# A change to a kernel

A Trainium2 kernel in raw Bass. Each change is traced through the code before it is run; then its result is given, and at the end why.

## The inputs

From the reference program:

~~~python
D_MODEL = 2048
BATCH = 1
SEQ = 512
DEPTH = 1
CHUNK = 64
Q_BLOCK = 128
SB_HEADS = 8
SB_HEAD_DIM = 128
SB_WIDTH = SB_HEADS * SB_HEAD_DIM
SA_HEADS = 8
SA_HEAD_DIM = 128
SA_WIDTH = SA_HEADS * SA_HEAD_DIM
IDX_HEADS = 16
IDX_DIM = 64
TOPK_MAX = 256
RMS_EPS = 1e-6
IN_WIDTH = 4 * SB_WIDTH + 4 * SA_WIDTH + IDX_HEADS * IDX_DIM + IDX_DIM + IDX_HEADS + 2 * D_MODEL
kernel_name = "hybrid_stickbreak_dsa_gated_block"
_drawn_inputs = setup_inputs
def setup_inputs(seed: int = 0) -> dict:
    key = jax.random.key(seed)
    ks = jax.random.split(key, 7)
    x = jax.random.normal(ks[0], (BATCH, SEQ, D_MODEL), jnp.float32)
    norm_gain = 1.0 + 0.01 * jax.random.normal(ks[1], (DEPTH, D_MODEL), jnp.float32)
    w_in = jax.random.normal(ks[2], (DEPTH, D_MODEL, IN_WIDTH), jnp.float32) * D_MODEL ** -0.5
    w_branch_sb = jax.random.normal(ks[3], (DEPTH, SB_WIDTH, D_MODEL), jnp.float32) * SB_WIDTH ** -0.5
    w_branch_sa = jax.random.normal(ks[4], (DEPTH, SA_WIDTH, D_MODEL), jnp.float32) * SA_WIDTH ** -0.5
    w_out = jax.random.normal(ks[5], (DEPTH, D_MODEL, D_MODEL), jnp.float32) * D_MODEL ** -0.5
    final_norm_gain = 1.0 + 0.01 * jax.random.normal(ks[6], (D_MODEL,), jnp.float32)
    return {"x": x, "norm_gain": norm_gain, "w_in": w_in, "w_branch_sb": w_branch_sb,
            "w_branch_sa": w_branch_sa, "w_out": w_out, "final_norm_gain": final_norm_gain}
def setup_inputs(seed=0):
    import zlib
    import numpy as np
    out = dict(_drawn_inputs(seed))
    spreads = {}
    factors = {'norm_gain': 3.462, 'final_norm_gain': 5.574}
    for name, (base, spread) in spreads.items():
        noise = np.random.default_rng([zlib.crc32(name.encode()), seed]).standard_normal(out[name].shape)
        drawn = base * np.exp(spread * noise) if base else spread * noise
        out[name] = __import__('jax').numpy.asarray(drawn.astype(out[name].dtype))
    for name, factor in factors.items():
        out[name] = (out[name] * factor).astype(out[name].dtype)
    return out
~~~

## The kernel

This version passes the check below. Parts that the changes do not touch are left out, as marked.

~~~python
from contextlib import ExitStack
import concourse.bass as bass
from concourse import mybir
D_MODEL, SEQ = 2048, 512
HEADS, HD = 8, 128
IDX_HEADS, IDX_DIM = 16, 64
TOPK = min(256, SEQ // 4)
EPS = 1e-6
P = 128
QT = SEQ // P
KT = D_MODEL // P
CW = 512
NS = KT // 2
RING = 4
LEAD = 2
BIG = 1e30
HIDDEN, TAKEN = -3.0e38, -3.4e38
COL_SB = 0
COL_QIX = 8 * HEADS * HD
COL_KIX = COL_QIX + IDX_HEADS * IDX_DIM
KW = IDX_DIM + IDX_HEADS
COL_GATE = COL_KIX + KW
C_QIX, C_SB, C_SA, C_GATE, C_BRANCH, C_OUT, C_END = 0, 2, 10, 18, 26, 30, 34
# ... lines 24 to 29 left out
TRI = sum(WK)
SMALL = 1024
def build(nc, x, norm_gain, w_in, w_branch_sb, w_branch_sa, w_out, final_gain, out):
    F, R, I = mybir.dt.float32, mybir.dt.float32r, mybir.dt.int32
    ALU, ACT, AX = mybir.AluOpType, mybir.ActivationFunctionType, mybir.AxisListType
    ds = bass.ds
    place = {}
    def at(name, shape, dt, offset):
        return nc.alloc_sbuf_tensor_at(name, [P] + shape, dt, offset=offset)
    top = [(nc.sbuf_base + 31) // 32 * 32]
    def region(name, size):
        place[name] = top[0]
        top[0] += size
        return place[name]
    TILE = 4 * SEQ
# ... lines 45 to 50 left out
    work = region("work", 11 * TILE + 2 * 4 * TRI)
# ... lines 52 to 56 left out
    u_hi = at("u_hi", [KT, SEQ], R, place["u_hi"])
    u_lo = at("u_lo", [KT, SEQ], R, place["u_lo"])
    hres = at("hres", [QT, D_MODEL], F, place["u_hi"])
    area = at("area", [32, SEQ], F, place["area"])
    area_r = at("area_r", [32, SEQ], R, place["area"])
    xs = at("xs", [QT, D_MODEL], F, place["area"])
    stage = at("stage", [2, 2, CW], F, place["stage"])
    w_hi = at("w_hi", [RING, 2, CW], R, place["w_hi"])
    w_lo = at("w_lo", [RING, 2, CW], R, place["w_lo"])
# ... lines 66 to 70 left out
    w2 = work + 6 * TILE + 8 * TRI
    full = at("full", [2, SEQ], F, w2)
    eb = at("eb", [2, SEQ], F, w2 + 2 * TILE)
    og = at("og", [SEQ], F, w2 + 4 * TILE)
    ixw = at("ixw", [KT, KW], F, work + 6 * TILE)
    ixw_hi = at("ixw_hi", [KT, KW], R, work + 6 * TILE + 4 * KT * KW)
    ixw_lo = at("ixw_lo", [KT, KW], R, work + 6 * TILE + 8 * KT * KW)
# ... lines 78 to 83 stand in the diff
    relu = at("relu", [2, SEQ], F, work + 8 * TILE)
    score = at("score", [2, SEQ], F, work + 10 * TILE)
    dist_i = at("dist_i", [TRI], I, work + 3 * TILE)
    o_first = at("o_first", [4, SEQ], F, w2)
    o_in = at("o_in", [8, SEQ], F, work)
    mix = at("mix", [QT, SEQ], F, work + 8 * TILE)
    mix_sa = at("mix_sa", [SEQ], F, work + 12 * TILE)
# ... lines 91 to 96 left out
    far = at("far", [TRI], F, place["far"])
    ident = at("ident", [P], F, place["const"])
    big_ident = at("big_ident", [P], R, place["const"] + 4 * P)
    neg_tri = at("neg_tri", [P], R, place["const"] + 8 * P)
    neg_one = at("neg_one", [P], R, place["const"] + 12 * P)
    before = at("before", [P], F, place["const"] + 16 * P)
# ... lines 103 to 111 left out
    wix = small("wix", [QT, IDX_HEADS])
    gain = small("gain", [KT])
    top8 = small("top8", [8])
    ss, var, root, rinv, tmp, rstd = [small(n, [QT]) for n in ("ss", "var", "root", "rinv", "tmp", "rstd")]
    nmax, psum_p, pinv = [small(n, [QT]) for n in ("nmax", "psum_p", "pinv")]
    slope = small("slope", [HEADS])
    ssq = small("ssq", [QT, 4])
    early = small("early", [QT])
# ... lines 120 to 151 stand in the diff
    z_done, e_step, e_ready, sp_step, sp_ready = sem("z_done"), sem("e_step"), sem("e_ready"), sem("sp_step"), sem("sp_ready")
    sp_hi, sp_lo, c_done = sem("sp_hi"), sem("sp_lo"), sem("c_done")
    w_full, w_low, av_done = sem("w_full"), sem("w_low"), sem("av_done")
    gate_exp, silu_step, o_ready, o_stored = sem("gate_exp"), sem("silu_step"), sem("o_ready"), sem("o_stored")
    lg_ready, max_ready, p_exp, inv_ready, p_ready = sem("lg_ready"), sem("max_ready"), sem("p_exp"), sem("inv_ready"), sem("p_ready")
    pt_done, pt_hi = sem("pt_done"), sem("pt_hi")
    sigmoid_ready = sem("sigmoid_ready")
    o_loaded = [sem(f"o_loaded{i}") for i in range(4)]
    o_first_hi, o_hi, o_lo = sem("o_first_hi"), sem("o_hi"), sem("o_lo")
    branch_sa_done, attn_free, mix_ready, mix_hi, mix_lo = (
        sem("branch_sa_done"), sem("attn_free"), sem("mix_ready"), sem("mix_hi"), sem("mix_lo"))
    res_loaded, fgain_loaded, h_ready, sq_done, y_stored = (
        sem("res_loaded"), sem("fgain_loaded"), sem("h_ready"), sem("sq_done"), sem("y_stored"))
    y_ready = [sem(f"y_ready{i}") for i in range(4)]
    Y_CUTS = (0, 768, 1280, 1536, D_MODEL)
    def y_part(i, part):
        return hg_last[:, i, :] if part == 3 else hres[:, i, Y_CUTS[part]:Y_CUTS[part + 1]]
    early_step, fin_step = sem("early_step"), sem("fin_step")
    hg_ready, last_done = sem("hg_ready"), sem("last_done")
    SCALE = float(HD) ** -0.5
    HALVES = (slice(0, IDX_DIM), slice(IDX_DIM, P))
    def returned(t):
        return o_first[:, t, :] if t < 4 else o_in[:, (t - 4) % 8, :]
    def bank_done(eng, c, e, strips=NS, done=proj_done, m=None):
        if e < 3:
            eng.wait_ge(done, (c if m is None else m) * 3 + (e + 1))
        else:
            eng.wait_ge(strip_used, c * NS + strips)
    SA_LOOPS = ((0, 4), (4, 6), (6, HEADS))
    V_LOOP = 4
    block = nc.Block()
# ... lines 183 to 199 stand in the diff
                               else source(s)[:, :, col:col + CW])
            def rows(w):
# ... lines 202 to 209 stand in the diff
                load_chunk(c, rows(win), c * CW + (COL_GATE - C_GATE * CW))
            with sp.Fori(C_BRANCH, C_OUT) as c:
                load_chunk(c, branch_rows, c * CW - C_BRANCH * CW)
            with sp.Fori(C_OUT, C_END) as c:
                load_chunk(c, rows(wout), c * CW - C_OUT * CW)
            for i in range(QT):
                for part in (0, 1):
                    cols = slice(Y_CUTS[part], Y_CUTS[part + 1])
                    sp.wait_ge(y_ready[part], i + 1)
                    sp.dma_start(out_rows[i][:, cols], hres[:, i, cols]).then_inc(y_stored, 16)
            sp.wait_ge(y_stored, 16 * 4 * QT)
        @block.gpsimd
        def _(pool):
            g = nc.gpsimd
            g.memset(ident[:, :], 0.0).then_inc(consts, 1)
# ... lines 225 to 227 left out
            pool.wait_ge(consts, 4)
            g.affine_select(out=ident[:, :], in_=ident[:, :], compare_op=ALU.not_equal, fill=1.0,
                            base=0, pattern=[[-1, P]], channel_multiplier=1).then_inc(masks, 1)
            g.affine_select(out=before[:, :], in_=before[:, :], compare_op=ALU.is_gt, fill=0.0,
# ... lines 232 to 238 stand in the diff
            pool.wait_ge(consts, 5)
            pool.nop(nofuse=True).then_inc(og_free, 1)
            def store_head(hh):
                pool.wait_ge(o_ready, hh + 1)
# ... lines 243 to 258 left out
            pool.wait_ge(strip_used, NS * C_OUT)
# ... lines 260 to 263 left out
        def _(act):
            A = nc.scalar.activation
            def split_hi(c, s):
                act.wait_ge(strip_loaded[s % 2], c * (16 * NS // 2) + 16 * (s // 2 + 1))
                if not (isinstance(c, int) and NS * c + s < RING):
                    act.wait_ge(strip_used, c * NS + (s - RING + 1))
                A(w_hi[:, s % RING, :, :], stage[:, s % 2, :, :], ACT.Copy).then_inc(strip_hi, 1)
            def chunk(c, steps=()):
                for s in range(NS):
                    split_hi(c, s + LEAD)
                    if s < len(steps) and steps[s]:
                        steps[s]()
            def apart():
                act.nop(nofuse=True)
            def evacuate(c, dst):
                for e in range(4):
                    bank_done(act, c, e)
                    apart()
                    A(dst(e), proj[e][:, :], ACT.Copy).then_inc(proj_free, 1)
            def evacuate_rows(c, dst):
                for i in range(QT):
                    bank_done(act, c, i)
# ... lines 286 to 343 stand in the diff
                        A(area_r[rows_, 16 + 8 * c + 2 * e + par, :], proj[e][rows_, :],
                          ACT.Copy).then_inc(qix_hi_ready, 1)
            def relu_step(qi, s):
                def f():
                    for h in (2 * s, 2 * s + 1):
                        n = IDX_HEADS * (qi - 1) + h
                        act.wait_ge(dots_done, n + 1)
                        if n >= 2:
                            act.wait_ge(relu_used, n - 1)
                        A(relu[:, n % 2, 0:WQ[qi]], attn[h % 4][:, 0:WQ[qi]], ACT.Relu).then_inc(relu_ready, 1)
# ... lines 354 to 366 left out
            def stage_qk(hh, q_slot, k_slot):
                def f():
                    act.wait_ge(strip_used, hh * NS + (NS * C_SA - NS + 3))
                    apart()
                    A(qh[:, :], area[:, ds(q_slot, 1), :], ACT.Copy, scale=SCALE).then_inc(qk_hi, 1)
                    A(kh[:, :], area[:, ds(k_slot, 1), :], ACT.Copy).then_inc(qk_hi, 1)
# ... lines 373 to 433 left out
            def sa_steps(n, slot):
# ... lines 435 to 440 left out
                def turned_high(i):
                    if i == 0:
                        act.wait_ge(pt_done, n * 4 + 4)
                    A(x_hi[:, OK[i]:OK[i] + WK[i]], attn[i][:, 0:WK[i]], ACT.Copy).then_inc(pt_hi, 1)
# ... lines 445 to 464 left out
                def f():
                    for t in ts:
                        if t % 4 == 0:
                            act.wait_ge(o_loaded[t // 4], 16)
                        if t == 4:
                            act.wait_ge(strip_used, NS * C_BRANCH)
                        A(u_hi[:, t, :], returned(t), ACT.Copy).then_inc(o_hi, 1)
                return f
            def sigmoid_steps(c):
                def f(e):
                    def g():
                        t = area[:, 8 * (c - C_BRANCH) + 2 * e:8 * (c - C_BRANCH) + 2 * e + 2, :] \
                            if isinstance(c, int) else area[:, ds(c * 8 + (2 * e - 8 * C_BRANCH), 2), :]
                        A(t, t, ACT.Sigmoid).then_inc(sigmoid_ready, 1)
                    return g
# ... lines 480 to 515 left out
            for i in range(QT):
# ... lines 517 to 524 left out
                for part in (2, 3):
                    cols = slice(Y_CUTS[part], Y_CUTS[part + 1])
# ... lines 527 to 529 left out
        def _(dve):
            V = nc.vector
            def split_lo(c, s):
                dve.wait_ge(strip_hi, c * NS + (s + 1))
                V.tensor_tensor(w_lo[:, s % RING, :, :], stage[:, s % 2, :, :],
                                w_hi[:, s % RING, :, :].bitcast(F), ALU.subtract).then_inc(strip_lo, 1)
            def chunk(c, steps=()):
                for s in range(NS):
                    split_lo(c, s + LEAD)
                    if s < len(steps) and steps[s]:
                        steps[s]()
            def rsqrt(cols, k, first, between=()):
                between = list(between)
                def step(ins):
                    ins.then_inc(norm_step, 1)
                    if between:
                        between.pop(0)()
                v_, r_, t_, y_, s_ = (t[:, cols] for t in (var, root, tmp, rinv, ss))
                step(V.tensor_scalar(v_, s_, 1.0 / D_MODEL, EPS, ALU.mult, ALU.add))
                dve.wait_ge(rooted, k)
                step(V.reciprocal(y_, r_))
                dve.wait_ge(norm_step, first + 2)
                step(V.tensor_tensor(t_, y_, y_, ALU.mult))
                dve.wait_ge(norm_step, first + 3)
                step(V.tensor_tensor(t_, t_, v_, ALU.mult))
                dve.wait_ge(norm_step, first + 4)
                step(V.tensor_scalar(t_, t_, -0.5, 1.5, ALU.mult, ALU.add))
                dve.wait_ge(norm_step, first + 5)
                step(V.tensor_tensor(rstd[:, cols], y_, t_, ALU.mult))
            V.memset(blank[:, :].bitcast(F), 0.0).then_inc(blank_ready, 1)
            for h in range(HEADS):
                V.memset(slope[:, h:h + 1], -(2.0 ** (-8.0 * (h + 1) / HEADS)))
            dve.wait_ge(masks, 3)
# ... lines 563 to 622 stand in the diff
                        h = 16 + 8 * c + 2 * e + par
                        m = V.tensor_tensor(area_r[HALVES[1 - par], h, :], proj[e][rows_, :],
                                            area_r[rows_, h, :].bitcast(F), ALU.subtract)
                    m.then_inc(proj_free, 1)
            def score_step(qi, s):
                w = WQ[qi]
                acc = score[:, qi % 2, 0:w]
                for h in (2 * s, 2 * s + 1):
                    n = IDX_HEADS * (qi - 1) + h
# ... lines 632 to 638 stand in the diff
                        dve.wait_ge(relu_used, n)
                        V.scalar_tensor_tensor(acc, relu[:, n % 2, 0:w], wix[:, qi, h:h + 1], acc,
                                               ALU.mult, ALU.add).then_inc(relu_used, 1)
                if s == NS - 1:
                    dve.wait_ge(relu_used, IDX_HEADS * qi)
# ... lines 644 to 646 left out
            def pick_round(qi, r):
# ... lines 648 to 654 left out
                if r == ROUNDS - 1:
                    dve.wait_ge(pick_step, base + 2)
                    V.tensor_scalar(acc, acc, TAKEN, BIG, ALU.not_equal, ALU.mult).then_inc(pick_step, 1)
                    dve.wait_ge(pick_step, base + 3)
                    t = far[:, OQ[qi]:OQ[qi] + w]
                    V.tensor_tensor(t, t, acc, ALU.add).then_inc(far_ready, 1)
# ... lines 661 to 663 left out
                    def f():
                        if qi >= 2:
                            for r in range(ROUNDS // NS):
                                pick_round(qi - 1, ROUNDS // NS * s + r)
                        if qi < QT:
                            score_step(qi, s)
# ... lines 670 to 674 left out
                def f():
                    dve.wait_ge(qk_hi, hh * 2 + 2)
                    V.scalar_tensor_tensor(ql[:, :], area[:, ds(q_slot, 1), :], SCALE, qh[:, :].bitcast(F),
                                           ALU.mult, ALU.subtract).then_inc(qk_lo, 1)
                    V.tensor_tensor(kl[:, :], area[:, ds(k_slot, 1), :], kh[:, :].bitcast(F),
                                    ALU.subtract).then_inc(qk_lo, 1)
# ... lines 681 to 738 left out
            def sa_steps(n, slot):
# ... lines 740 to 754 left out
                def turned_low(i):
                    dve.wait_ge(pt_hi, n * 4 + i + 1)
                    V.tensor_tensor(x_lo[:, OK[i]:OK[i] + WK[i]], attn[i][:, 0:WK[i]],
                                    x_hi[:, OK[i]:OK[i] + WK[i]].bitcast(F), ALU.subtract).then_inc(w_low, 1)
# ... lines 759 to 782 left out
                def f():
                    for t in ts:
                        dve.wait_ge(o_hi, t - 3)
                        V.tensor_tensor(u_lo[:, t, :], returned(t), u_hi[:, t, :].bitcast(F),
                                        ALU.subtract).then_inc(o_lo, 1)
# ... lines 788 to 794 left out
                def f():
                    for e in range(4):
                        bank_done(dve, c, e, strips=NS // 2)
                        dve.wait_ge(sigmoid_ready, m * 4 + e + 1)
                        V.tensor_tensor(mix[:, e, :], proj[e][:, :], area[:, slot_of(c, e, 0), :],
                                        ALU.mult).then_inc(proj_free, 1)
# ... lines 801 to 831 left out
            def residual(c, tiles=range(QT), done=bank_done):
# ... lines 833 to 838 left out
                for i in tiles:
                    t = hres[:, i, sl]
                    dve.wait_ge(sq_done, m * 4 + i + 1)
                    V.tensor_tensor(t, t, fgain[:, sl], ALU.mult).then_inc(hg_ready, 1)
# ... lines 843 to 851 left out
            for s in range(SHARED, NS):
                t = 2 * (s - SHARED)
                dve.wait_ge(strip_hi, NS * C_LAST + s + 1)
                V.tensor_tensor(last_lo[:, t:t + 2, :], stage[:, s % 2, :, :],
                                last_hi[:, t:t + 2, :].bitcast(F), ALU.subtract).then_inc(strip_lo, 1)
# ... lines 857 to 861 left out
            V.tensor_scalar(early[:, :], ss[:, :], 1.0 / D_MODEL, EPS, ALU.mult, ALU.add).then_inc(early_step, 1)
            for i in range(QT):
                t = hres[:, i, CW * m:D_MODEL]
                dve.wait_ge(last_done, i + 1)
                V.tensor_tensor(t, proj[i][:, :], t, ALU.add).then_inc(h_ready, 1)
                dve.wait_ge(h_ready, 4 * m + i + 1)
                V.tensor_tensor(hg_last[:, i, :], t, fgain[:, CW * m:D_MODEL], ALU.mult).then_inc(hg_ready, 1)
                v_, r_, t_, y_ = (a[:, i:i + 1] for a in (var, root, tmp, rinv))
                dve.wait_ge(early_step, QT + 1)
# ... lines 871 to 877 stand in the diff
                dve.wait_ge(fin_step, 5 * i + 3)
                V.tensor_scalar(t_, t_, -0.5, 1.5, ALU.mult, ALU.add).then_inc(fin_step, 1)
                dve.wait_ge(fin_step, 5 * i + 4)
                V.tensor_tensor(rstd[:, i:i + 1], y_, t_, ALU.mult).then_inc(fin_step, 1)
                dve.wait_ge(fin_step, 5 * i + 5)
                dve.wait_ge(hg_ready, 4 * m + i + 1)
                for part in (0, 1):
                    t = hres[:, i, Y_CUTS[part]:Y_CUTS[part + 1]]
                    V.tensor_scalar(t, t, rstd[:, i:i + 1], None, ALU.mult).then_inc(y_ready[part], 1)
        @block.tensor
        def _(pe):
            def mm3(out_, a_hi, a_lo, b_hi, b_lo, start, stop, free=False):
                nc.tensor.matmul(out_, a_hi, b_hi, start=start, stop=False, skip_group_check=free)
                nc.tensor.matmul(out_, a_hi, b_lo, start=False, stop=False, skip_group_check=free)
                return nc.tensor.matmul(out_, a_lo, b_hi, start=False, stop=stop, skip_group_check=free)
            def strip(c, s, first, last, tokens=None, banks=proj, free_of=None, done=proj_done,
                      ready=None):
                pe.wait_ge(strip_lo, c * NS + (s + 1))
                if ready:
                    ready(2 * s + 1)
                for e in range(4):
                    for j in range(2):
# ... lines 900 to 903 left out
                        cols = slice(P * e, P * e + P)
# ... lines 905 to 916 left out
                m.then_inc(strip_used, 1)
            def chunk(c, steps=(), tokens=None, ready=None):
                def bank_free(e):
                    if tokens == "mixed" and not isinstance(c, int):
                        pe.wait_ge(h_ready, c * 4 + (e - 3 - 4 * C_OUT))
                    elif not (isinstance(c, int) and c == 0):
                        pe.wait_ge(proj_free, c * 4 + (e - 3))
                for s in range(NS):
# ... lines 925 to 942 stand in the diff
                            t == 0, t == KT - 1)
                if ts[-1] == KT - 1:
                    m.then_inc(kw_done, 1)
            def keep_busy(n):
                for _ in range(n):
                    nc.tensor.matmul(proj[3][:, :], blank[:, 0:P], blank[:, :], start=True, stop=True)
            pe.wait_ge(blank_ready, 1)
            keep_busy(4)
# ... lines 951 to 992 stand in the diff
                        q = area_r[:, 16 + h, P * qi:P * qi + P]
                        o_ = attn[h % 4][:, 0:WQ[qi]]
                        nc.tensor.matmul(o_, q, kix_lo[:, 0:WQ[qi]], start=True, stop=False)
                        nc.tensor.matmul(o_, q, kix_hi[:, 0:WQ[qi]], start=False, stop=True).then_inc(dots_done, 1)
                return f
            for c in range(C_SB, C_SB + 4):
# ... lines 999 to 1060 left out
            def branch_chunk(c):
# ... lines 1062 to 1069 left out
                ready = (lambda t: pe.wait_ge(o_lo, t + 1)) if isinstance(c, int) else None
                for s in range(NS):
# ... lines 1072 to 1074 left out
                    else:
                        strip(c, s, s == h, s == NS - 1, banks=attn, free_of=sa_free, done=branch_sa_done,
                              ready=ready)
# ... lines 1078 to 1086 left out
            for i in range(QT):
                for t in range(2 * SHARED, KT):
                    if i == 0 and t % 2 == 0:
                        pe.wait_ge(strip_lo, NS * C_LAST + t // 2 + 1)
                    cols = slice(P * i, P * i + P)
# ... lines 1092 to 1110 left out
~~~

## The check

Each version is built for the chip and then run in the instruction-level simulator with its race detector on. The run must end, and the outputs must be finite and agree with the reference within bounds. A version can fail by a data race, a semaphore race, a deadlock, NaN or inf, wrong values, a read of memory that it has not written, or a refusal by the build. The simulator fills memory that was never written with NaN and refuses most reads of bytes that still belong to an earlier tile. The race detector takes semaphore waits and drains, with what follows from them, as order. Queue order serves between TensorE's matmuls and transposes, except in the row-tile case below; on another engine it does not order a compute instruction's write after an earlier compute instruction's read, whatever the distance. It also counts as data races, when nothing orders them, two engines on one PSUM bank and 32-partition quadrant, reads included; two matmuls from different row tiles of one tiling mode into one bank and quadrant; and two Pool instructions in which different Q7 cores both read or both write the same 16 partitions, the cores being counted from each operand's start partition. A wait on an engine's compute instruction covers its earlier compute instructions. Most reads of SBUF or PSUM bytes last written under another tensor's name are refused, padding included.

## Change 1, to the kernel above

~~~diff
--- before.py
+++ after.py
@@ -78,6 +78,8 @@
     junk = at("junk", [D_MODEL], F, place["u_lo"] + 12 * TILE)
     gain_rows = at("gain_rows", [P], F, place["late"])
     blank = at("blank", [CW], R, place["late"] + 4 * P)
+    rstd_row = at("rstd_row", [SEQ], F, place["late"] + 4 * P + 4 * CW)
+    rstd_cols = at("rstd_cols", [QT, P], F, work + 14 * TILE)
     kix_hi = at("kix_hi", [SEQ], R, work)
     kix_lo = at("kix_lo", [SEQ], R, work + TILE)
     kw_t = at("kw_t", [SEQ], F, work + 2 * TILE)
@@ -120,32 +122,41 @@
     proj = [nc.alloc_psum_tensor(f"proj{i}", [P, CW], F) for i in range(4)]
     attn = [nc.alloc_psum_tensor(f"attn{i}", [P, CW], F) for i in range(4)]
     kw_bank = attn[3]
-    def unit(kp, late):
-        return 2 * kp + late
-    UNITS = KT
-    FIRST_TURNED = {0: 1, 2: 2, 1: 3, 3: 4}
-    UNIT_BANK = [attn[j] for j in (0, 1, 3, 2)] + [attn[(j - 4) % 3] for j in range(4, UNITS)]
-    BEFORE_IT = {4: 0, 5: 1, 6: 3}
+    TURN_BANKS = 3
+    HEAD_START = 4
+    KEYS_FROM = 4
+    def turn_bank(k):
+        return attn[k % TURN_BANKS]
+    def keys_slot(p):
+        return KEYS_FROM + p // 2
+    def raw_u(k):
+        return xs[:, :, P * k:P * k + P]
+    def by_tile(ap):
+        return ap.rearrange("p (i t) -> p i t", i=QT)
     o_dram = nc.dram_tensor("o_scratch", (2 * HEADS, P, SEQ), F, kind="Internal").ap()
     win = w_in[0].rearrange("(t p) e -> p t e", p=P)
     wsb = w_branch_sb[0].rearrange("(t p) e -> p t e", p=P)
     wsa = w_branch_sa[0].rearrange("(t p) e -> p t e", p=P)
     wout = w_out[0].rearrange("(t p) e -> p t e", p=P)
-    x_rows = x[0].rearrange("(i p) d -> i p d", p=P)
+    x_cols = x[0].rearrange("(i p) d -> p i d", p=P)
     out_rows = out[0].rearrange("(i p) d -> i p d", p=P)
     def sem(name):
         return nc.alloc_semaphore(name)
     strip_loaded = [sem("strip_loaded0"), sem("strip_loaded1")]
     strip_hi, strip_lo, strip_used = sem("strip_hi"), sem("strip_lo"), sem("strip_used")
     proj_done, proj_free = sem("proj_done"), sem("proj_free")
-    x_loaded = [sem(f"x_loaded{i}") for i in range(QT)]
+    x_loaded = [sem(f"x_loaded{p}") for p in range(NS)]
     gain_loaded, ixw_loaded, consts, masks = sem("gain_loaded"), sem("ixw_loaded"), sem("consts"), sem("masks")
-    sumsq, norm_step, rooted, xn_ready = sem("sumsq"), sem("norm_step"), sem("rooted"), sem("xn_ready")
+    sumsq, norm_step, rooted = sem("sumsq"), sem("norm_step"), sem("rooted")
+    cols_ready, cols_turned, row_ready = sem("cols_ready"), sem("cols_turned"), sem("row_ready")
+    first_hi, first_lo = sem("first_hi"), sem("first_lo")
+    raw_ready, raw_scaled, un_hi_ready, un_lo_ready = (
+        sem("raw_ready"), sem("raw_scaled"), sem("un_hi_ready"), sem("un_lo_ready"))
     gain_turned, gain_ready, blank_ready = sem("gain_turned"), sem("gain_ready"), sem("blank_ready")
     xt_done, u_hi_ready, u_lo_ready = sem("xt_done"), sem("u_hi_ready"), sem("u_lo_ready")
-    ixw_hi_ready, ixw_lo_ready, kw_done, kw_copied = sem("ixw_hi_ready"), sem("ixw_lo_ready"), sem("kw_done"), sem("kw_copied")
+    ixw_hi_ready, ixw_lo_ready, kw_done, kw_scaled = sem("ixw_hi_ready"), sem("ixw_lo_ready"), sem("kw_done"), sem("kw_scaled")
     kix_hi_ready, kix_lo_ready = sem("kix_hi_ready"), sem("kix_lo_ready")
-    wix_turned, wix_ready, dist_ready, far_ready = sem("wix_turned"), sem("wix_ready"), sem("dist_ready"), sem("far_ready")
+    wix_turned, wix_step, wix_ready, dist_ready, far_ready = sem("wix_turned"), sem("wix_step"), sem("wix_ready"), sem("dist_ready"), sem("far_ready")
     qix_hi_ready = sem("qix_hi_ready")
     dots_done, relu_ready, relu_used, pick_step = sem("dots_done"), sem("relu_ready"), sem("relu_used"), sem("pick_step")
     og_free, qk_hi, qk_lo, v_hi, v_lo = sem("og_free"), sem("qk_hi"), sem("qk_lo"), sem("v_hi"), sem("v_lo")
@@ -183,17 +194,13 @@
     with block:
         @block.sync
         def _(sp):
-            for i in range(QT):
-                sp.dma_start(xs[:, i, :], x_rows[i]).then_inc(x_loaded[i], 16)
-                if i == 0:
-                    sp.dma_start(gain_rows[0:KT, :], norm_gain[0].rearrange("(t p) -> t p", p=P)
-                                 ).then_inc(gain_loaded, 16)
+            def load_x(p):
+                sp.dma_start(xs[:, :, 2 * P * p:2 * P * p + 2 * P], x_cols[:, :, 2 * P * p:2 * P * p + 2 * P]
+                             ).then_inc(x_loaded[p], 16)
             def load_strip(c, s, src):
                 if not (isinstance(c, int) and NS * c + s < 2):
                     sp.wait_ge(strip_lo, c * NS + (s - 1))
                 sp.dma_start(stage[:, s % 2, :, :], src).then_inc(strip_loaded[s % 2], 16)
-                if isinstance(c, int) and NS * c + s == 1:
-                    sp.dma_start(ixw[:, :, :], win[:, :, COL_KIX:COL_KIX + KW]).then_inc(ixw_loaded, 16)
             def load_chunk(c, source, col):
                 for s in range(NS):
                     load_strip(c, s, source(s)[:, :, ds(col, CW)] if not isinstance(col, int)
@@ -202,8 +209,21 @@
                 return lambda s: w[:, 2 * s:2 * s + 2, :]
             def branch_rows(s):
                 return (wsb if s < NS // 2 else wsa)[:, 2 * (s % (NS // 2)):2 * (s % (NS // 2)) + 2, :]
-            for c in range(C_QIX, C_SB):
-                load_chunk(c, rows(win), COL_QIX + CW * c)
+            def first_strip(s):
+                load_strip(C_QIX, s, rows(win)(s)[:, :, COL_QIX:COL_QIX + CW])
+            load_x(0)
+            first_strip(0)
+            load_x(1)
+            first_strip(1)
+            for p in range(2, 5):
+                load_x(p)
+            first_strip(2)
+            for p in range(5, NS):
+                load_x(p)
+            sp.dma_start(ixw[:, :, :], win[:, :, COL_KIX:COL_KIX + KW]).then_inc(ixw_loaded, 16)
+            for s in range(3, NS):
+                first_strip(s)
+            load_chunk(C_QIX + 1, rows(win), COL_QIX + CW)
             with sp.Fori(C_SB, C_GATE) as c:
                 load_chunk(c, rows(win), c * CW + (COL_SB - C_SB * CW))
             with sp.Fori(C_GATE, C_BRANCH) as c:
@@ -232,7 +252,7 @@
                             base=0, pattern=[[1, P]], channel_multiplier=-1).then_inc(masks, 1)
             g.affine_select(out=cst[:, 0, :], in_=cst[:, 0, :], compare_op=ALU.is_gt, fill=-1.0,
                             base=0, pattern=[[1, P]], channel_multiplier=-1).then_inc(masks, 1)
-            pool.wait_ge(xn_ready, 2 * QT)
+            pool.wait_ge(u_lo_ready, KT)
             for i in range(QT):
                 g.iota(dist_i[:, OQ[i]:OQ[i] + WQ[i]], pattern=[[-1, WQ[i]]], base=P * i,
                        channel_multiplier=1).then_inc(dist_ready, 1)
@@ -286,58 +306,83 @@
                     apart()
                     d = dst(slice(P * i, P * i + P))
                     A(d, proj[i][:, :].rearrange("p (h d) -> p h d", h=4), ACT.Copy).then_inc(proj_free, 1)
-            def turned_u_high(n):
-                act.wait_ge(xt_done, FIRST_TURNED[n] if n < 4 else n + 1)
-                tokens = slice(2 * P * (n % 2), 2 * P * (n % 2) + 2 * P)
-                for j in range(2):
-                    k = 2 * (n // 2) + j
-                    A(u_hi[:, k, tokens], UNIT_BANK[n][:, 2 * P * j:2 * P * j + 2 * P], ACT.Copy,
-                      scale=gain[:, k:k + 1]).then_inc(u_hi_ready, 1)
+            def turned_high(k):
+                act.wait_ge(xt_done, k + 1)
+                A(u_hi[:, k, :], turn_bank(k)[:, :], ACT.Copy, scale=gain[:, k:k + 1]).then_inc(u_hi_ready, 1)
+            def turned_raw(k):
+                if k < HEAD_START:
+                    act.wait_ge(u_lo_ready, k + 1)
+                else:
+                    act.wait_ge(xt_done, k + 1)
+                A(raw_u(k), by_tile(turn_bank(k)[:, :]), ACT.Copy, scale=gain[:, k:k + 1]).then_inc(raw_ready, 1)
+            def turned_pair(p):
+                for k in (2 * p, 2 * p + 1):
+                    turned_raw(k)
+                    turned_high(k)
+            def normal_high(p):
+                for k in (2 * p, 2 * p + 1):
+                    act.wait_ge(raw_scaled, k + 1)
+                    if k == 2 * p:
+                        act.wait_ge(strip_used, keys_slot(p) + 2)
+                    A(by_tile(u_hi[:, k, :]), raw_u(k), ACT.Copy).then_inc(un_hi_ready, 1)
             def sum_of_squares(i):
-                act.wait_ge(x_loaded[i], 16)
-                if i:
+                if i == 0:
+                    for p in range(NS):
+                        act.wait_ge(x_loaded[p], 16)
+                else:
                     act.wait_ge(sumsq, i)
                 A(junk[:, :], xs[:, i, :], ACT.Square, accum_out=ss[:, i:i + 1]).then_inc(sumsq, 1)
-            def root_of(i):
-                act.wait_ge(norm_step, 6 * i + 1)
-                A(root[:, i:i + 1], var[:, i:i + 1], ACT.Sqrt).then_inc(rooted, 1)
+            act.dma_start(gain_rows[0:KT, :], norm_gain[0].rearrange("(t p) -> t p", p=P)).then_inc(gain_loaded, 16)
             nc.scalar.preload_act_table_set("sqrt_and_others")
-            sum_of_squares(0)
-            root_of(0)
             act.wait_ge(gain_turned, 1)
             A(gain[:, :], kw_bank[:, 0:KT], ACT.Copy).then_inc(gain_ready, 1)
             act.wait_ge(gain_ready, 1)
-            sum_of_squares(1)
-            root_of(1)
-            sum_of_squares(2)
-            root_of(2)
-            turned_u_high(unit(0, 0))
-            sum_of_squares(3)
-            root_of(3)
-            split_hi(0, 0)
-            turned_u_high(unit(0, 1))
+            turned_high(0)
+            act.wait_ge(strip_loaded[0], 16)
+            A(w_hi[:, 0, 0, :], stage[:, 0, 0, :], ACT.Copy).then_inc(first_hi, 1)
+            turned_high(1)
+            A(w_hi[:, 0, 1, :], stage[:, 0, 1, :], ACT.Copy).then_inc(strip_hi, 1)
+            turned_high(2)
+            turned_raw(0)
+            turned_raw(1)
+            turned_high(3)
             split_hi(0, 1)
-            turned_u_high(unit(1, 0))
-            turned_u_high(unit(1, 1))
-            act.wait_ge(ixw_loaded, 16)
-            A(ixw_hi[:, :, :], ixw[:, :, :], ACT.Copy).then_inc(ixw_hi_ready, 1)
-            def next_units_high(kp):
+            turned_raw(2)
+            turned_raw(3)
+            def in_first(s):
                 def f():
-                    turned_u_high(unit(kp, 0))
-                    turned_u_high(unit(kp, 1))
+                    if s + 2 < NS:
+                        turned_pair(s + 2)
+                    if s == 0:
+                        sum_of_squares(0)
+                    elif s == 1:
+                        sum_of_squares(1)
+                        sum_of_squares(2)
+                    elif s == 2:
+                        sum_of_squares(3)
+                        act.wait_ge(norm_step, 1)
+                        A(root[:, :], var[:, :], ACT.Sqrt).then_inc(rooted, 1)
+                        act.wait_ge(ixw_loaded, 16)
+                        A(ixw_hi[:, :, :], ixw[:, :, :], ACT.Copy).then_inc(ixw_hi_ready, 1)
+                    elif s == NS - 1:
+                        normal_high(0)
+                        normal_high(1)
+                return f
+            def in_second(s):
+                def f():
+                    if s < 6:
+                        normal_high(s + 2)
+                    if s == 5:
+                        act.wait_ge(kw_scaled, 1)
+                        for rows_ in HALVES:
+                            A(kix_hi[rows_, :], kw_t[0:IDX_DIM, :], ACT.Copy).then_inc(kix_hi_ready, 1)
+                    if s == 6:
+                        act.wait_ge(dist_ready, QT)
+                        A(far[:, :], dist_i[:, :], ACT.Abs).then_inc(far_ready, 1)
+                        nc.scalar.preload_act_table_set("natural_log_exp_and_others")
                 return f
             for c in range(C_QIX, C_SB):
-                if c == C_QIX:
-                    chunk(c, [next_units_high(kp) for kp in range(2, NS)])
-                else:
-                    act.wait_ge(kw_done, 1)
-                    for rows_ in HALVES:
-                        A(kix_hi[rows_, :], kw_bank[0:IDX_DIM, :], ACT.Copy).then_inc(kix_hi_ready, 1)
-                    A(kw_t[0:KW, :], kw_bank[0:KW, :], ACT.Copy).then_inc(kw_copied, 1)
-                    act.wait_ge(dist_ready, QT)
-                    A(far[:, :], dist_i[:, :], ACT.Abs).then_inc(far_ready, 1)
-                    nc.scalar.preload_act_table_set("natural_log_exp_and_others")
-                    chunk(c)
+                chunk(c, [(in_second if c else in_first)(s) for s in range(NS)])
                 for e in range(4):
                     bank_done(act, c, e)
                     for par, rows_ in enumerate(HALVES):
@@ -563,60 +608,93 @@
             V.tensor_scalar(big_ident[:, :], ident[:, :], BIG, None, ALU.mult)
             V.tensor_copy(neg_tri[:, :], cst[:, 0, :])
             V.tensor_copy(neg_one[:, :], cst[:, 1, :]).then_inc(consts, 1)
-            def turned_u_low(n):
-                dve.wait_ge(u_hi_ready, 2 * n + 2)
-                tokens = slice(2 * P * (n % 2), 2 * P * (n % 2) + 2 * P)
-                for j in range(2):
-                    k = 2 * (n // 2) + j
-                    V.scalar_tensor_tensor(u_lo[:, k, tokens], UNIT_BANK[n][:, 2 * P * j:2 * P * j + 2 * P],
-                                           gain[:, k:k + 1], u_hi[:, k, tokens].bitcast(F),
-                                           ALU.mult, ALU.subtract).then_inc(u_lo_ready, 1)
-            def row_scale(i):
-                dve.wait_ge(sumsq, i + 1)
-                rsqrt(slice(i, i + 1), i + 1, 6 * i)
-                dve.wait_ge(norm_step, 6 * i + 6)
-            def normal(i, cols=slice(0, D_MODEL)):
-                V.tensor_scalar(xs[:, i, cols], xs[:, i, cols], rstd[:, i:i + 1], None,
-                                ALU.mult).then_inc(xn_ready, 1)
-            for i in range(QT - 1):
-                row_scale(i)
-                normal(i, slice(0, CW))
+            def turned_low(k):
+                dve.wait_ge(u_hi_ready, k + 1)
+                if k < HEAD_START:
+                    V.scalar_tensor_tensor(u_lo[:, k, :], turn_bank(k)[:, :], gain[:, k:k + 1],
+                                           u_hi[:, k, :].bitcast(F), ALU.mult, ALU.subtract).then_inc(u_lo_ready, 1)
+                else:
+                    V.tensor_tensor(by_tile(u_lo[:, k, :]), raw_u(k), by_tile(u_hi[:, k, :].bitcast(F)),
+                                    ALU.subtract).then_inc(u_lo_ready, 1)
+            def scale_raw(p):
+                for k in (2 * p, 2 * p + 1):
+                    dve.wait_ge(raw_ready, k + 1)
+                    V.tensor_tensor(raw_u(k), raw_u(k), by_tile(rstd_row[:, :]), ALU.mult).then_inc(raw_scaled, 1)
+            def normal_low(p):
+                for k in (2 * p, 2 * p + 1):
+                    dve.wait_ge(un_hi_ready, k + 1)
+                    V.tensor_tensor(by_tile(u_lo[:, k, :]), raw_u(k), by_tile(u_hi[:, k, :].bitcast(F)),
+                                    ALU.subtract).then_inc(un_lo_ready, 1)
             dve.wait_ge(gain_ready, 1)
-            turned_u_low(unit(0, 0))
-            row_scale(QT - 1)
-            normal(QT - 1, slice(0, CW))
-            split_lo(0, 0)
-            turned_u_low(unit(0, 1))
+            turned_low(0)
+            dve.wait_ge(first_hi, 1)
+            V.tensor_tensor(w_lo[:, 0, 0, :], stage[:, 0, 0, :], w_hi[:, 0, 0, :].bitcast(F),
+                            ALU.subtract).then_inc(first_lo, 1)
+            turned_low(1)
+            dve.wait_ge(strip_hi, 1)
+            V.tensor_tensor(w_lo[:, 0, 1, :], stage[:, 0, 1, :], w_hi[:, 0, 1, :].bitcast(F),
+                            ALU.subtract).then_inc(strip_lo, 1)
+            turned_low(2)
+            turned_low(3)
             split_lo(0, 1)
-            turned_u_low(unit(1, 0))
-            turned_u_low(unit(1, 1))
-            for i in range(QT):
-                normal(i, slice(CW, D_MODEL))
-            def next_units_low(kp):
+            def in_first(s):
                 def f():
-                    turned_u_low(unit(kp, 0))
-                    turned_u_low(unit(kp, 1))
-                    if kp == 2:
+                    if s + 2 < NS:
+                        turned_low(2 * s + 4)
+                        turned_low(2 * s + 5)
+                    if s == 2:
+                        dve.wait_ge(sumsq, QT)
+                        rsqrt(slice(0, QT), 1, 0)
+                        dve.wait_ge(norm_step, 6)
+                        for i in range(QT):
+                            V.tensor_scalar(rstd_cols[:, i, :], neg_one[:, :].bitcast(F), rstd[:, i:i + 1], -1.0,
+                                            ALU.mult, ALU.mult).then_inc(cols_ready, 1)
                         dve.wait_ge(ixw_hi_ready, 1)
                         V.tensor_tensor(ixw_lo[:, :, :], ixw[:, :, :], ixw_hi[:, :, :].bitcast(F),
                                         ALU.subtract).then_inc(ixw_lo_ready, 1)
+                    elif s == 3:
+                        dve.wait_ge(cols_turned, 1)
+                        V.tensor_copy(rstd_row[:, :], kw_bank[:, :]).then_inc(row_ready, 1)
+                        dve.wait_ge(row_ready, 1)
+                    elif s >= 4:
+                        scale_raw(2 * s - 8)
+                        scale_raw(2 * s - 7)
+                    if s == NS - 1:
+                        normal_low(0)
+                        normal_low(1)
                 return f
+            def index_keys_scaled():
+                dve.wait_ge(kw_done, 1)
+                V.tensor_tensor(kw_t[0:KW, :], kw_bank[0:KW, :], rstd_row[0:KW, :], ALU.mult).then_inc(kw_scaled, 1)
             def index_keys_low():
                 dve.wait_ge(kix_hi_ready, 2)
-                dve.wait_ge(kw_copied, 1)
                 for rows_ in HALVES:
-                    V.tensor_tensor(kix_lo[rows_, :], kw_bank[0:IDX_DIM, :], kix_hi[0:IDX_DIM, :].bitcast(F),
+                    V.tensor_tensor(kix_lo[rows_, :], kw_t[0:IDX_DIM, :], kix_hi[0:IDX_DIM, :].bitcast(F),
                                     ALU.subtract).then_inc(kix_lo_ready, 1)
-                dve.wait_ge(far_ready, 1)
-                V.memset(far[0:P // 2, P // 2:P], BIG)
             def index_weights():
                 dve.wait_ge(wix_turned, 1)
                 V.tensor_scalar(wix[:, :, :],
                                 attn[0][:, 0:QT * KW].rearrange("p (i e) -> p i e", i=QT)[:, :, IDX_DIM:KW],
-                                IDX_HEADS ** -0.5 * IDX_DIM ** -0.5, None, ALU.mult).then_inc(wix_ready, 1)
+                                IDX_HEADS ** -0.5 * IDX_DIM ** -0.5, None, ALU.mult).then_inc(wix_step, 1)
+                dve.wait_ge(wix_step, 1)
+                for i in range(QT):
+                    V.tensor_scalar(wix[:, i, 0:IDX_HEADS // 2], wix[:, i, 0:IDX_HEADS // 2], rstd[:, i:i + 1], None,
+                                    ALU.mult).then_inc(wix_ready, 1)
+            def in_second(s):
+                def f():
+                    if s < 6:
+                        normal_low(s + 2)
+                    if s == 2:
+                        index_keys_scaled()
+                    elif s == 6:
+                        index_keys_low()
+                    elif s == 7:
+                        index_weights()
+                        dve.wait_ge(far_ready, 1)
+                        V.memset(far[0:P // 2, P // 2:P], BIG)
+                return f
             for c in range(C_QIX, C_SB):
-                chunk(c, [next_units_low(kp) for kp in range(2, NS)] if c == C_QIX
-                      else [index_keys_low, index_weights])
+                chunk(c, [(in_second if c else in_first)(s) for s in range(NS)])
                 for e in range(4):
                     dve.wait_ge(qix_hi_ready, 8 * c + 2 * e + 2)
                     for par, rows_ in enumerate(HALVES):
@@ -632,7 +710,7 @@
                     dve.wait_ge(relu_ready, n + 1)
                     if h == 0:
                         if n == 0:
-                            dve.wait_ge(wix_ready, 1)
+                            dve.wait_ge(wix_ready, QT)
                         V.tensor_scalar(acc, relu[:, n % 2, 0:w], wix[:, qi, h:h + 1], None,
                                         ALU.mult).then_inc(relu_used, 1)
                     else:
@@ -871,7 +949,7 @@
                 dve.wait_ge(sq_done, 4 * m + i + 1)
                 V.scalar_tensor_tensor(v_, ssq[:, i, m:m + 1], 1.0 / D_MODEL, early[:, i:i + 1],
                                        ALU.mult, ALU.add).then_inc(fin_step, 1)
-                dve.wait_ge(rooted, QT + i + 1)
+                dve.wait_ge(rooted, i + 2)
                 V.reciprocal(y_, r_).then_inc(fin_step, 1)
                 dve.wait_ge(fin_step, 5 * i + 2)
                 V.tensor_scalar(t_, v_, y_, y_, ALU.mult, ALU.mult).then_inc(fin_step, 1)
@@ -925,18 +1003,15 @@
                     strip(c, s, s == 0, s == NS - 1, tokens, free_of=bank_free, ready=ready)
                     if s < len(steps) and steps[s]:
                         steps[s]()
-            def turn_x(i, kp, last=None):
-                n = unit(kp, i // 2)
-                for j in range(2):
-                    k = 2 * kp + j
-                    m = nc.tensor.transpose(UNIT_BANK[n][:, P * (2 * j + i % 2):P * (2 * j + i % 2) + P],
-                                            xs[:, i, P * k:P * k + P], ident[:, :])
-                if i % 2:
-                    m.then_inc(xt_done, 1)
-            def turn_unit(n):
-                pe.wait_ge(u_lo_ready, 2 * BEFORE_IT.get(n, n - 3) + 2)
-                for i in (2 * (n % 2), 2 * (n % 2) + 1):
-                    turn_x(i, n // 2)
+            def turn_x(k):
+                if k % 2 == 0:
+                    pe.wait_ge(x_loaded[k // 2], 16)
+                if k >= TURN_BANKS:
+                    pe.wait_ge(u_lo_ready, k - TURN_BANKS + 1)
+                    pe.wait_ge(raw_ready, k - TURN_BANKS + 1)
+                for i in range(QT):
+                    m = nc.tensor.transpose(turn_bank(k)[:, P * i:P * i + P], xs[:, i, P * k:P * k + P], ident[:, :])
+                m.then_inc(xt_done, 1)
             def index_keys(ts):
                 for t in ts:
                     m = mm3(kw_bank[0:KW, :], ixw_hi[:, t, :], ixw_lo[:, t, :], u_hi[:, t, :], u_lo[:, t, :],
@@ -951,42 +1026,59 @@
             pe.wait_ge(masks, 1)
             pe.wait_ge(gain_loaded, 16)
             nc.tensor.transpose(kw_bank[:, 0:KT], gain_rows[0:KT, :], ident[0:KT, 0:KT]).then_inc(gain_turned, 1)
-            keep_busy(14)
-            for i in range(QT):
-                pe.wait_ge(xn_ready, i + 1)
-                if i == 0:
-                    pe.wait_ge(gain_ready, 1)
-                for kp in range(2):
-                    turn_x(i, kp)
-                keep_busy((9, 11, 8, 7)[i])
+            keep_busy(4)
+            turn_x(0)
+            turn_x(1)
+            keep_busy(6)
+            def first_strip():
+                for j in range(2):
+                    pe.wait_ge(u_lo_ready, j + 1)
+                    if j == 0:
+                        pe.wait_ge(first_lo, 1)
+                    else:
+                        pe.wait_ge(strip_lo, 1)
+                    for e in range(4):
+                        cols = slice(P * e, P * e + P)
+                        m = mm3(proj[e][:, :], w_hi[:, 0, j, cols], w_lo[:, 0, j, cols],
+                                u_hi[:, j, :], u_lo[:, j, :], j == 0, False)
+                m.then_inc(strip_used, 1)
             def between_strips(s):
-                def f():
-                    if s == 0:
-                        pe.wait_ge(xn_ready, 2 * QT)
-                    for n in (unit(s + 2, 0), unit(s + 2, 1)) if s + 2 < NS else ():
-                        turn_unit(n)
-                    if s == 1:
+                if s + 2 < NS:
+                    turn_x(2 * s + 4)
+                    turn_x(2 * s + 5)
+                if s == KEYS_FROM - 1:
+                    pe.wait_ge(cols_ready, QT)
+                    for i in range(QT):
+                        m = nc.tensor.transpose(kw_bank[:, P * i:P * i + P], rstd_cols[:, i, :], ident[:, :])
+                    m.then_inc(cols_turned, 1)
+                elif s >= KEYS_FROM:
+                    if s == KEYS_FROM:
                         pe.wait_ge(ixw_lo_ready, 1)
-                        index_keys((0, 1, 2, 3))
-                    elif s > 1:
-                        index_keys((2 * s, 2 * s + 1))
-                return f
+                        pe.wait_ge(row_ready, 1)
+                    index_keys(range(4 * (s - KEYS_FROM), 4 * (s - KEYS_FROM) + 4))
+            first_strip()
+            turn_x(2)
+            turn_x(3)
+            between_strips(0)
+            for s in range(1, NS):
+                strip(C_QIX, s, False, s == NS - 1, ready=lambda t: pe.wait_ge(u_lo_ready, t + 1))
+                between_strips(s)
             def turn_wix():
-                pe.wait_ge(kw_copied, 1)
+                pe.wait_ge(kw_scaled, 1)
+                pe.wait_ge(u_lo_ready, KT)
+                pe.wait_ge(raw_ready, KT)
                 for i in range(QT):
                     m = nc.tensor.transpose(attn[0][:, KW * i:KW * i + KW], kw_t[0:KW, P * i:P * i + P],
                                             ident[0:KW, 0:KW])
                 m.then_inc(wix_turned, 1)
-            chunk(C_QIX, [between_strips(s) for s in range(NS)],
-                  ready=lambda t: pe.wait_ge(u_lo_ready, 2 * (t + 1)))
-            chunk(C_QIX + 1, [turn_wix])
+            chunk(C_QIX + 1, [None] * 6 + [turn_wix], ready=lambda t: pe.wait_ge(un_lo_ready, t + 1))
             def dots(qi, s):
                 def f():
                     for h in (2 * s, 2 * s + 1):
                         n = IDX_HEADS * (qi - 1) + h
                         if n == 0:
                             pe.wait_ge(kix_lo_ready, 2)
-                            pe.wait_ge(wix_ready, 1)
+                            pe.wait_ge(wix_ready, QT)
                             pe.wait_ge(proj_free, 4 * C_SB)
                         if n >= 4:
                             pe.wait_ge(relu_ready, n - 3)
~~~

### Trace

1. Hunks in order.
   - Tensors: `rstd_row` and `rstd_cols` are added.
   - Helpers: `turn_bank` (attn 0 to 2), `keys_slot`, `raw_u` (a view of `xs`) and `by_tile` are added. `x_loaded` becomes eight column-pair semaphores.
   - Semaphores: `raw_ready`, `raw_scaled`, `un_hi_ready`, `un_lo_ready`, `cols_ready`, `cols_turned`, `row_ready`, `first_hi`, `first_lo`, `kw_scaled` and `wix_step` are new.
   - SP: loads x by columns, interleaved with strips of chunk 0, then `ixw`.
   - Pool: the iota wait becomes `u_lo_ready >= KT`.
   - ScalarE: transposed unnormalised u goes to `u_hi` and to `raw_u`. Sums of squares move inside chunk 0, one root serves all tiles, and `normal_high` runs later.
   - VectorE: `turned_low`, `scale_raw`, `normal_low`, the rstd broadcast, key scaling and `wix` scaling.
   - The final `rooted` wait becomes `i + 2`.
   - TensorE: new transposes, a split first strip, keys from strip 4, and `turn_wix` after strip 6 of chunk 1.

2. Space of the new tensors. A TILE is 2048 bytes. `ixw`, `ixw_hi` and `ixw_lo` take 3·16·80·4 = 15360 bytes from work+6 TILE, ending at 13.5 TILE. `rstd_cols` takes 14 to 15 TILE, so it does not meet them. The size of "late" is in left-out lines. `rstd_cols` is written by `tensor_scalar` before the transposes that wait on `cols_ready >= 4`. `rstd_row` is written by the copy behind `row_ready`, ahead of `scale_raw` in step 4. Its value is (-1)·rstd·(-1) = rstd in every column of `rstd_cols`, so each transpose gives the rstd of its tokens on every row.

3. Turn banks. `turn_x(3)` reuses attn[0] and waits `u_lo_ready >= 1` and `raw_ready >= 1`. `turn_x(4)` waits for 2 and 2, and `turn_x(15)` for 13 and 13. Readers of tile k-3 are `turned_high`, `turned_raw` and, for k-3 < 4, `turned_low`. All have finished by those counts. For k < 4, `turned_raw` waits `u_lo_ready >= k + 1`, so ScalarE and VectorE do not read one bank together. For k >= 4, VectorE reads `raw_u`, not the bank. No bank conflict is seen here.

4. Does the start deadlock? ScalarE does high 0, strip half 0, high 1, strip half 1, then waits `xt_done >= 3`. TensorE reaches `turn_x(2)` after `first_strip`, which needs `u_lo_ready >= 2`, `first_lo` and `strip_lo >= 1`. VectorE supplies all three from what ScalarE has already done. `turn_x(3)` needs raw 0, which ScalarE issues before high 3. The later `cols_ready` wait of TensorE comes after strip 3, and VectorE gives it at its step 2. This closes.

5. Only half of `wix` is multiplied by rstd: `wix[:, i, 0:IDX_HEADS // 2]`. Is that a wrong scale? `kw_t` is already multiplied by `rstd_row`, so all 16 weights carry their factor. Heads 0 to 7 come from chunk 0, whose u is unnormalised. Heads 8 to 15 come from chunk 1, which waits `un_lo_ready`. The relu commutes with a positive factor, so the extra rstd belongs only to heads 0 to 7. The slice is right.

6. Overwriting u while the keys still read it: tiles 2p and 2p+1 are read by `index_keys` after strip 4 + p//2. `normal_high(p)` waits `strip_used >= 6 + p//2`, the mark of the next strip, which covers those matmuls. For p = 0 it is 6. For p = 7 it is 9, strip 0 of chunk 1, needing only tiles 0 and 1 normalised at the end of chunk 0. No cycle and no early write.

7. The sum of squares. It reads `A(junk[:, :], xs[:, i, :], ACT.Square, accum_out=ss[:, i:i + 1])`, so partition p of tile i needs original x row 128i+p over all 2048 columns. `raw_u(k)` is `xs[:, :, P * k:P * k + P]`. Does ScalarE write it before the sums? The queue runs raw 0, raw 1, raw 2, raw 3 before the chunk. Step s = 0 runs `turned_pair(2)`: raw 4, high 4, raw 5, high 5. Only then comes `sum_of_squares(0)`.
   So columns 0 to 767 of `xs[:, 0, :]` hold gain-scaled transposed data. `sum_of_squares(1)` and (2) follow `turned_pair(3)`, with 1024 columns replaced. `sum_of_squares(3)` follows `turned_pair(4)`, with 1280 replaced.

8. Is the read ordered after those writes? `sum_of_squares(0)` waits only on the eight `x_loaded` semaphores. Earlier ScalarE waits may cover some: raw 5 and high 5 wait `xt_done >= 6`, and `turn_x(5)` waited `raw_ready >= 3`, so raw 0 to 2 are covered. Raw 3, 4 and 5 are covered by nothing: no ScalarE wait depends on `raw_ready >= 4` or more. This is a read after a write on one engine without a wait. The Trainium skill's VectorE page records stale reads of exactly this kind, including a ScalarE accumulator output used by the next operation.

9. The other direction: after `sum_of_squares(0)` reads all of `xs[:, 0, :]`, step 1 issues `split_hi(0, 3)` and then raw 6, which writes `xs[:, :, 768:896]`. The waits in between are `strip_loaded[1] >= 32` and `xt_done >= 7`. `turn_x(6)` waits `raw_ready >= 4` and `u_lo_ready >= 4`, all from instructions that precede the sum. Strip 3's load waits only `strip_lo >= 2`. The wait `sumsq >= 1` stands in `sum_of_squares(1)`, after raw 6 and raw 7. ScalarE queue order does not order a write after an earlier read, so this pair is a race as well. The same holds between `sum_of_squares(2)` and raw 8.

10. The values would also be wrong. The replaced columns hold x·gain with the gain near 3.46, squared near 12, and belong to other rows. For tile 0, 6 of 16 blocks are inflated, so `ss` becomes about 5 times the true sum, and rstd falls by more than half. That enters all later projections, finite but wrong.

11. Remaining places: `junk` covers `u_lo` tiles 12 to 15, and VectorE waits `sumsq >= QT` at step 2, before `turned_low(12)` at step 4. One early root makes `rooted >= i + 2` consistent. `wix_ready >= QT` matches four increments.

12. Weighing: the unordered ScalarE accesses to `xs` (steps 8 and 9) exist on every schedule and are met during chunk 0. The wrong statistics (step 10) are certain too, but would show only when outputs are compared. The forecast is a data race on `xs` between the `raw_u` writes and the sum-of-squares reads, with wrong values behind it.

Verdict before the run: it fails with a data race (chance of passing: 3 in 100).

### Result

The version failed with a data race.

~~~text
RaceCondition: Single-core race (core 0)
READ(xs_54) without proper synchronization with prior op WRITE(xs_54) which is Activation instruction #13, but this READ is only synchronized with Activation instructions through #12.
Prior Instruction I-549 : ACT Activation wait:S[u_lo_ready]>=4 out=[dt.float32@xs_54_set+384:[[8192, 128], [2048, 4], [1, 128]]] in=[dt.float32@attn0_set:[[512, 128], [1, 512]], 0, dt.float32@gain_101_set+3:[[16, 128], [1, 1]], 0] func=ActivationFunctionType.Copy  update:S[raw_ready]++1
Current Instruction I-568 : ACT Activation wait:S[x_loaded7]>=16 out=[dt.float32@junk_73_set:[[2048, 128], [1, 2048]], dt.float32@ss_103_set:[[4, 128], [1, 1]]] in=[dt.float32@xs_54_set:[[8192, 128], [1, 2048]], 0, 1, 0] func=ActivationFunctionType.Square  update:S[sumsq]++1
~~~

## Trying a fix

Steps 7 to 9 found it: I-549 is `turned_raw(3)` (`xs` offset 384, `u_lo_ready` 4), I-568 is `sum_of_squares(0)`; synchronization reaches Activation #12, not #13. All sums must precede raw writes. Same slip: `scale_raw(7)` overwrites tiles 14, 15 without waiting for `turned_low`'s reads.

~~~diff
--- before.py
+++ after.py
@@ -344,4 +344,7 @@
             A(w_hi[:, 0, 1, :], stage[:, 0, 1, :], ACT.Copy).then_inc(strip_hi, 1)
             turned_high(2)
+            for i in range(QT):
+                sum_of_squares(i)
+            act.wait_ge(sumsq, QT)
             turned_raw(0)
             turned_raw(1)
@@ -354,11 +357,5 @@
                     if s + 2 < NS:
                         turned_pair(s + 2)
-                    if s == 0:
-                        sum_of_squares(0)
-                    elif s == 1:
-                        sum_of_squares(1)
-                        sum_of_squares(2)
-                    elif s == 2:
-                        sum_of_squares(3)
+                    if s == 2:
                         act.wait_ge(norm_step, 1)
                         A(root[:, :], var[:, :], ACT.Sqrt).then_inc(rooted, 1)
@@ -619,4 +616,5 @@
             def scale_raw(p):
                 for k in (2 * p, 2 * p + 1):
+                    dve.wait_ge(u_lo_ready, k + 1)
                     dve.wait_ge(raw_ready, k + 1)
                     V.tensor_tensor(raw_u(k), raw_u(k), by_tile(rstd_row[:, :]), ALU.mult).then_inc(raw_scaled, 1)
~~~

The sums read loaded x, and `sumsq >= QT` orders every raw write after them. The new `x_loaded` waits do not close a cycle: SP needs only `strip_lo >= 1`, supplied from earlier ScalarE work. `u_lo_ready >= k + 1` counts increments already issued by VectorE. `junk` is still finished before `turned_low(12)`. The remaining risk is a hidden fault, such as `rstd_row` meeting another tensor in "late", whose size is not printed. Chance of passing: 80 in 100.

The patched version passed the check.

In the patched code the sums precede raw 0, and the kernel passes the check; it was not run on a chip. The patch cures the fault. "All sums must precede raw writes" holds only while raw u lands in unsummed columns of `xs`: sums per column pair would do too. Raw 0, hence `turn_x(3)` and strip 1, now waits for all of x. No message names `scale_raw(7)`. By the code no other wait orders its writes to tiles 14 and 15 after the reads in `turned_low`, but no run tested the added wait alone.

## Why change 1 failed

The rule is the one stated with the check: ScalarE queue order does not order its own accesses to `xs`; a semaphore wait or a drain must. Before the change every in-place write of `xs[:, i, :]` came from VectorE after `row_scale(i)`, which waits `sumsq >= i + 1`. A chip would be harmed too: 768 columns of tile 0 are already replaced in program order, so a wait alone would leave rstd wrong. The wrong output itself is not run.

The trace in hindsight. The forecast of the trace was right. Step 8 decided it: cover through raw 2, raw 3 open, as in the message. Step 8 is false in "stale reads of exactly this kind": the page's cases are consecutive operations, and one intervening VectorE operation removed the staleness, while high 5 stands between raw 5 and the sum. The overwritten values of steps 7 and 10 carry the harm instead: 6, 8, 8 and 10 blocks replaced, and (10 + 6·12)/16 is about 5.1. Step 9's reverse race is real in the code but not in the message. The patched version lacks it, since `sumsq >= QT` is waited for before raw 0. Step 2 left the size of "late" open as left-out lines, and the passing run keeps that layout.

To carry over. When normalisation is deferred and intermediates are written in place over the input, list every later read of that input, such as a sum of squares over full rows. Check both that it comes before the first overwrite of the bytes it reads in program order and that a semaphore wait or a drain orders the two, even on one ScalarE queue.
